# A change to a kernel

A Trainium2 kernel in raw Bass. Each change is traced through the code before it is run; then its result is given, and at the end why.

## The inputs

From the reference program:

~~~python
D_MODEL = 2048
BATCH = 1
SEQ = 256
DEPTH = 1
CHUNK = 64
Q_BLOCK = 128
MIX_WIDTH = D_MODEL
DIFF_HEADS = 4
DIFF_QK_DIM = 128
DIFF_V_DIM = 2 * DIFF_QK_DIM
DIFF_WIDTH = DIFF_HEADS * DIFF_V_DIM
GMLP_CHUNK = 128
GMLP_GROUPS = 8
GMLP_GROUP_DIM = 128
GMLP_WIDTH = GMLP_GROUPS * GMLP_GROUP_DIM
IN_DIM = 3 * DIFF_HEADS * 2 * DIFF_QK_DIM // 2 * 2 // 2 * 1 + 0
IN_DIM = 2 * (DIFF_HEADS * 2 * DIFF_QK_DIM) + DIFF_WIDTH + 2 * GMLP_WIDTH
NUM_BUCKETS = 32
MAX_DISTANCE = 128
FFN_HIDDEN = ((8 * D_MODEL // 3 + 255) // 256) * 256
PLE_DIM = 256
EPS = 1e-6
NEG_INF = -1e30
N_META = 16
POOL_WIDTH = D_MODEL
POOL_WINDOWS = (2, 4, 8, 16)
N_POOL_GROUPS = len(POOL_WINDOWS)
POOL_GROUP = POOL_WIDTH // N_POOL_GROUPS
CONV_WIDTH = D_MODEL
CONV_K = 3
N_BRANCHES = 2
FFN_HIDDEN_2 = ((8 * D_MODEL // 3 + 255) // 256) * 256
IN_PROJ_WIDTH = POOL_WIDTH + 3 * CONV_WIDTH + N_BRANCHES * D_MODEL
_drawn_inputs = setup_inputs
def setup_inputs(seed=0):
    out = dict(first_inputs(seed))
    for name, value in second_inputs(seed + 1).items():
        if name != "x":
            out[name + "_2"] = value
    return out
def setup_inputs(seed=0):
    import zlib
    import numpy as np
    out = dict(_drawn_inputs(seed))
    spreads = {}
    factors = {'lambda_k1': 2.957,
     'lambda_q2': 2.884,
     'gmlp_ln_b': 7.168,
     'norm_mix_g_2': 2.977,
     'b_gate_2': 8.0,
     'pool_scale_2': 30.933,
     'norm_ffn_g_2': 14.984,
     'norm_final_g_2': 7.719}
    for name, (base, spread) in spreads.items():
        noise = np.random.default_rng([zlib.crc32(name.encode()), seed]).standard_normal(out[name].shape)
        drawn = base * np.exp(spread * noise) if base else spread * noise
        out[name] = __import__('jax').numpy.asarray(drawn.astype(out[name].dtype))
    for name, factor in factors.items():
        out[name] = (out[name] * factor).astype(out[name].dtype)
    return out
~~~

## The kernel

This version passes the check below. Parts that the changes do not touch are left out, as marked.

~~~python
import math
from contextlib import ExitStack
import numpy as np
import concourse.bass as bass
from concourse import mybir
ALU = mybir.AluOpType
ACT = mybir.ActivationFunctionType
AXX = mybir.AxisListType.X
F32 = mybir.dt.float32
F32R = mybir.dt.float32r
P = 128
D = 2048
T = 256
META = 16
TM = META + T
KT = D // P
GC = 512
MT = GC // P
HID = 5632
HEADS = 4
CHUNK = 64
EPS = 1e-6
QSCALE = 128 ** -0.5
LAM_INIT = 0.8 - 0.6 * math.exp(-0.3 * 0)
NEG = -1e30
LINE = 512
WINDOWS = (2, 4, 8, 16)
VT0 = META - 2
TV = TM - VT0
RAWS = 4
RING = 4
AHEAD = 3
V1 = {"attn": 0, "ffn": 16, "fin": 32, "mix2": 48, "ffn2": 64, "subln": 80}
V2 = {"bgate": 0, "pscale": 32, "conv": 48}
V1N, V2N = 82, 96
class Segment:
    def __init__(self, name, turns, kinds, pieces, reads, loads, peel=0):
        self.name, self.turns, self.kinds, self.pieces = name, turns, kinds, pieces
        self.reads = reads
        self.loads = loads
        self.peel = peel
        self.per_turn = pieces * len(kinds)
def schedule():
    s = []
    def add(*a, **k):
        s.append(Segment(*a, **k))
    def pair(w, col, row=0):
        return [(w, row, col, 2 * GC), (w, row, col + GC, 2 * GC)]
    add("v", 1, ["v"] * 2, 8, ("A", "token", 0), pair("w_in", 2048))
    add("qk", 2, ["qk"] * 2, 8, ("A", "halves", 0), pair("w_in", 0), peel=2)
    add("g", 1, ["g"] * 2, 8, ("A", "token", 0), pair("w_in", 4096))
    add("u", 1, ["u"] * 2, 8, ("A", "packed", 0), pair("w_in", 3072))
    add("out", 2, ["res_ffn"] * 2, 8, ("B", "halves", 4), pair("w_out", 0), peel=1)
    n = ffn(add, "f1", 12, ("ffn_w1", 0), ("ffn_w3", 0), "ffn_w2", ["part", "part", "res_gate"], "halves")
    add("plup", 1, ["plup"] * 4, 1, ("PT", "halves", 0), [("pl_w_up", 0, GC * g, 0) for g in range(4)])
    add("plgate", 2, ["plgate"] * 2, 8, ("A", "halves", n - 4), pair("pl_w_gate", 0))
    m, n = n, n + 4
    add("ga", 2, ["ga"] * 2, 8, ("B", "wide_halves", m), pair("w_in_2", 8192), peel=1)
    add("u2", 1, ["u2"] * 4, 8, ("B", "wide", m), [("w_in_2", 0, GC * g, 0) for g in range(4)])
    add("pool", 1, ["pool"] * 4, 2, ("A", "halves", n), [("pool_w_2", GC * g, 0, 0) for g in range(4)])
    n += 4
    add("conv", 2, ["cv", "cg", "cb"] * 2, 8, ("B", "conv", m),
        [("w_in_2", 0, c + GC * g, 2 * GC) for g in range(2) for c in (6144, 4096, 2048)])
    add("gbr", 2, ["gbr"] * 2, 8, ("B", "wide_halves", m), pair("w_in_2", 10240))
    add("cout", 2, ["cout"] * 2, 8, ("A", "halves", n), pair("conv_out_w_2", 0))
    n += 4
    add("wo", 2, ["res_ffn2"] * 2, 8, ("B", "halves", n), pair("w_o_2", 0))
    n += 4
    ffn(add, "f2", n + 4, ("w_gate_up_2", 0), ("w_gate_up_2", HID), "w_down_2", ["tpart", "tpart", "tlast"], "token")
    g = p = 0
    for x in s:
        x.g0, x.p0 = g, p
        g += x.turns * len(x.kinds)
        p += x.turns * x.per_turn
    return s, p
def ffn(add, name, n, gate, up, down, kinds, layout):
    src = n - 4
    for c, groups in enumerate((4, 4, 3)):
        first = 4 * GC * c
        add(f"{name}_up{c}", groups, ["gate", "up"], 8, ("A", "halves", src),
            [(gate[0], 0, gate[1] + first, GC), (up[0], 0, up[1] + first, GC)], peel=0 if c else 1)
        add(f"{name}_down{c}", 2, [kinds[c]] * 2, 2 * groups, ("B", layout, n),
            [(down, first, 0, 2 * GC), (down, first, GC, 2 * GC)], peel=2 if c == 2 else 0)
        n += groups
    return n + 4 if kinds[2] == "res_gate" else n
PER = {
# ... lines 87 to 91 left out
MORE = {"res_ffn": 2, "res_ffn2": 2, "part": 1, "res_gate": 1, "gate": 1, "up": 1, "plgate": 3, "ga": 1, "gbr": 1,
        "cg": 1, "cb": 1, "cout": 1, "u2": 2, "cv": 0}
SQUARED = {"res_ffn", "res_ffn2", "plgate"}
SIDE = {
# ... lines 96 to 108 left out
SIDE.setdefault(("u", 0), []).append("layer_norm")
class Tally:
    def __init__(self, sem):
        self.sem, self.n, self.turn, self.per = sem, 0, None, 0
    def mark(self, ins):
        ins.then_inc(self.sem, 1)
        self.n += 1
    def skip(self, k=1):
        self.n += k
    def now(self):
        return self.n if self.turn is None else self.turn * self.per + self.n
def turns_of(eng, seg, tallies, run, lead=0):
    per = [sum(PER.get(kind, (0,) * 5)[i] for kind in seg.kinds) for i in range(5)]
    whole = seg.turns if seg.turns == 1 else min(seg.turns, max(seg.peel, lead))
    for t in range(whole):
        run(t, t)
    left = seg.turns - whole
    if left == 1:
        run(whole, whole)
    elif left > 1:
        start = {i: t.n for i, t in tallies.items()}
        with eng.Fori(whole, seg.turns) as turn:
            for i, t in tallies.items():
                t.turn, t.per, t.n = turn, per[i], start[i] - whole * per[i]
            run(turn, None)
        for i, t in tallies.items():
            moved = t.n - (start[i] - whole * per[i])
            assert moved == per[i], (seg.name, seg.kinds, i, moved, per[i])
            t.turn, t.n = None, start[i] + left * per[i]
def bass_two_blocks(nc, ins, out):
    SEGS, TOTAL = schedule()
    with ExitStack() as ctx:
        def sem(name):
            return ctx.enter_context(nc.semaphore(name))
        def sb(name, shape, dt=F32):
            return ctx.enter_context(nc.sbuf_tensor(name, shape, dt))
        def overlay(**shapes):
            with ExitStack() as own:
                return [own.enter_context(nc.sbuf_tensor(n, s[0], s[1])) if isinstance(s, tuple) else
                        own.enter_context(nc.sbuf_tensor(n, s, F32)) for n, s in shapes.items()]
        raw = sb("raw", [P, RAWS, 4, GC])
        hi = sb("hi", [P, RING, 2, GC], F32R)
        lo = sb("lo", [P, RING, 2, GC], F32R)
        A = sb("A", [P, KT, 2 * T], F32R)
        line, _, = overlay(line=[P, HEADS, LINE], pad_line=[P, 1])
        _, ln_rows = overlay(pad_ln=[P, 4 * 2 * TM], ln_rows=[P, 2, 1024])
        _, qk = overlay(pad_qk=[P, 8 * 2 * TM], qk=[P, 16, T])
        _, xtok = overlay(pad_x=[P, 8 * 2 * TM], xtok=[P, 2, D])
        B = sb("B", [P, KT, 2 * TM], F32R)
        h = sb("h", [P, KT, T])
        pb_copy = sb("pb_copy", [P, MT, T])
        work = sb("work", [P, MT, T])
        ident = sb("ident", [P, P])
        ones = sb("ones", [P, P])
        vec1 = sb("vec1", [P, V1N])
        vec2 = sb("vec2", [P, V2N])
        small = sb("small", [P, 64])
        r_row = sb("r_row", [P, TM])
        r_fin = sb("r_fin", [P, T])
        sumsq = sb("sumsq", [P, 2, T])
        tiny = sb("tiny", [P, 2, TM])
        rstd_meta = sb("rstd_meta", [P, META])
        metaT = sb("metaT", [P, KT, META])
        p_in = sb("p_in", [P, 2, T])
        V, U, Gt, bias, wsT, bs_row, probs, probsT, o_head = overlay(
            V=[P, 2, 1024], U=[P, 8, T], Gt=[P, 2, 1024], bias=[P, HEADS, T], wsT=[P, 8, P], bs_row=[P, 8, P],
            probs=[P, 2, 3 * P], probsT=[P, 3 * P], o_head=[P, 2, T])
        _, relb_in, meta_in, vin1, vin2, relb, onehot, lamv, rb = overlay(
            v_skip=[P, 2048 - 8], relb_in=[32, HEADS], meta_in=[META, D], vin1=[V1N, P], vin2=[V2N, P], relb=[32, HEADS, P],
            onehot=[32, LINE], lamv=[P, 4, P], rb=[P, 2, P])
        _, ws_in = overlay(ws_skip=[P, 2 * 1024 + 2048 + 2048 + 1024 + 1024 + 1024], ws_in=[P, 8, P])
        silu_s, UP, PT = overlay(silu_s=[P, MT, T], UP=[P, KT, T], PT=([P, 2, 2 * T], F32R))
        G1, G2 = overlay(G1=[P, KT, T], G2=[P, KT, T])
        _, win_a, win_b, win_c = overlay(g1_a=[P, KT * T], win_a=[P, MT, TM], win_b=[P, MT, TM], win_c=[P, MT, TM])
        _, cvv, cvg, cvo = overlay(g1_b=[P, KT * T], cvv=[P, MT, TV], cvg=[P, MT, TV], cvo=[P, MT, T])
        _, HT, gfin_row = overlay(silu_b=[P, MT * T], HT=[P, 2, D], gfin_row=[P, D])
        sb("arena", [P, 10900])
        ps = ctx.enter_context(nc.psum_tensor("ps", [P, 8, 512], F32))
        skew = nc.dram_tensor("skewed_lines", [HEADS, P, LINE + 1], F32, kind="Internal").ap()
        raw_landed = [sem(f"raw_landed{i}") for i in range(RAWS)]
        hi_ready, lo_ready, pieces_used = sem("hi_ready"), sem("lo_ready"), sem("pieces_used")
        copied = sem("second_accumulators_copied")
        psum_free = sem("psum_free")
        act_ready = sem("act_ready")
        v_step, s_step = sem("v_step"), sem("s_step")
        to_act, to_dve = sem("to_act"), sem("to_dve")
        v_to_pe, s_to_pe, pe_done = sem("v_to_pe"), sem("s_to_pe"), sem("pe_done")
        consts_set, vecs_landed, early_landed = sem("consts_set"), sem("vecs_landed"), sem("early_landed")
        gmlp_normed = sem("gmlp_normed")
        left_scaled, right_scaled = sem("left_scaled"), sem("right_scaled")
        x_landed = [sem(f"x_landed{i}") for i in range(2)]
        skew_written, bias_landed, late_landed, stored = (
            sem("skew_written"), sem("bias_landed"), sem("late_landed"), sem("stored"))
        NVECS, NEARLY = 9, 9
        block = ctx.enter_context(nc.Block())
        def gain(name, k):
            v, at = (vec1, V1[name]) if name in V1 else (vec2, V2[name])
            return v[:, bass.ds(k + at, 1)]
        def row_of(r, n):
            return r.unsqueeze(1).to_broadcast([P, n, r.shape[1]])
        def some(buf, k, n, a, b):
            return buf[:, bass.ds(k, n), a:b]
        def by_token(x):
            return x.rearrange("p k t -> p t k")
        R = r_row[:, META:TM]
        V8 = V[:, :, :].rearrange("p a (k t) -> p (a k) t", t=T)
        o_sq = tiny[:, :, 0:T]
        r_tok = small[:, 0:2]
        @block.sync
        def _(sp):
            for name, src in (("attn", ins["attn_norm_g"][0]), ("ffn", ins["ffn_norm_g"][0]), ("fin", ins["final_norm_g"]),
                              ("mix2", ins["norm_mix_g_2"]), ("ffn2", ins["norm_ffn_g_2"]), ("subln", ins["subln_g"][0])):
                n = src.shape[0] // P
                sp.dma_start(vin1[V1[name]:V1[name] + n, :], src.rearrange("(k p) -> k p", p=P)).then_inc(vecs_landed, 16)
            sp.dma_start(vin2[0:32, :], ins["b_gate_2"].rearrange("(k p) -> k p", p=P)).then_inc(vecs_landed, 16)
            sp.dma_start(vin2[32:48, :], ins["pool_scale_2"].rearrange("(k p) -> k p", p=P)).then_inc(vecs_landed, 16)
            sp.dma_start(vin2[48:96, :], ins["conv_w_2"].rearrange("c (k p) -> (c k) p", p=P)).then_inc(vecs_landed, 16)
            for c in range(2):
                sp.dma_start(xtok[:, :, c * 1024:(c + 1) * 1024],
                             ins["x"][0].rearrange("(a p) d -> p a d", p=P)[:, :, c * 1024:(c + 1) * 1024]).then_inc(x_landed[c], 16)
            def small_loads():
                sp.dma_start(relb_in[:, :], ins["rel_bias"]).then_inc(early_landed, 16)
                sp.dma_start(onehot[:, :], ins["bucket_onehot"]).then_inc(early_landed, 16)
                sp.dma_start(ws_in[:, :, :], ins["gmlp_ws"][0].rearrange("g i j -> i g j")).then_inc(early_landed, 16)
                sp.dma_start(meta_in[:, :], ins["meta_tokens_2"]).then_inc(early_landed, 16)
                for j, name in enumerate(("lambda_q1", "lambda_k1", "lambda_q2", "lambda_k2")):
                    sp.dma_start(lamv[:, j, :], ins[name].to_broadcast([P, P])).then_inc(early_landed, 16)
                sp.dma_start(p_in[:, :, :], ins["p"][0, 0].rearrange("(a p) d -> p a d", p=P)).then_inc(early_landed, 16)
            def weights(name):
                w = ins[name]
                if name == "pool_w_2":
                    return w.rearrange("g (k p) n -> p (g k) n", p=P)
                return (w[0] if len(w.shape) == 3 else w).rearrange("(k p) n -> p k n", p=P)
# ... lines 242 to 268 left out
        PLUP = next(s for s in SEGS if s.name == "plup")
        def landed(n):
            extra = [sum(16 for u in range(2) if (PLUP.p0 // 2 + u) % RAWS == s) for s in range(RAWS)]
            first = PLUP.p0 // 2
            slot = n % RAWS
            return 16 * (n // RAWS + 1) + (extra[slot] if n >= first else 0)
        @block.gpsimd
        def _(pool):
            pool.memset(ident[:, :], 0.0).then_inc(consts_set, 1)
            pool.memset(ones[:, :], 1.0).then_inc(consts_set, 1)
            pool.wait_ge(consts_set, 2)
            pool.affine_select(out=ident[:, :], in_=ident[:, :], compare_op=ALU.not_equal, fill=1.0,
                               base=0, pattern=[[-1, P]], channel_multiplier=1).then_inc(consts_set, 1)
        def first_tile(seg, turn, g):
            if seg.kinds == ["gate", "up"]:
                return turn * MT
            if "cv" in seg.kinds:
                return turn * 2 * MT + g // 3 * MT
            return (turn * len(seg.kinds) + g) * MT
        def walk(eng, tallies, split, evacuate, side, last):
            at = {"split": AHEAD}
            for seg in SEGS:
                def run(turn, t):
                    base = seg.p0 + (t or 0) * seg.per_turn
                    def split_to(end):
                        while at["split"] < end:
                            n = turn * seg.per_turn + seg.p0 + at["split"]
                            if not isinstance(n, int) or n < TOTAL:
                                split(n, base + at["split"])
                            at["split"] += 1
                    for g, kind in enumerate(seg.kinds):
                        G = turn * len(seg.kinds) + seg.g0 + g
# ... lines 301 to 305 left out
                                def more():
                                    left[0] -= 1
                                    split_to(at["split"] + 1)
# ... lines 309 to 323 left out
        def _(act):
            asked, given, ready = Tally(to_act), Tally(to_dve), Tally(act_ready)
            own, pe_out, pe_in = Tally(s_step), Tally(pe_done), Tally(s_to_pe)
            def wait(tally):
                act.wait_ge(tally.sem, tally.now())
            def wait_alone(tally):
                act.wait_ge(tally.sem, tally.now())
                act.nop(nofuse=True)
            def split(n, slot):
                raw_slot = slot // 2 % RAWS
                if isinstance(n, int):
                    act.wait_ge(raw_landed[raw_slot], landed(n // 2))
                elif slot % 2 == 0 or slot < AHEAD:
                    act.wait_ge(raw_landed[raw_slot], turn_landed(n, slot))
                if not isinstance(n, int) or n >= RING:
                    act.wait_ge(pieces_used, n - RING + 1)
                act.activation(hi[:, slot % RING], raw[:, raw_slot, 2 * (slot % 2):2 * (slot % 2) + 2, :],
                               ACT.Copy).then_inc(hi_ready, 1)
            def turn_landed(n, slot):
                s = slot % (2 * RAWS)
                late = 16 * sum((PLUP.p0 // 2 + u) % RAWS == s // 2 for u in range(2)) if slot > PLUP.p0 else 0
                return (n - s) * (16 // (2 * RAWS)) + 16 + late
            before = [None]
            def copy_second(kind, G, end, b0):
                act.wait_ge(pieces_used, end)
                act.wait_ge(psum_free, G)
                if SQUARED & {kind, before[0]}:
                    wait(ready)
                before[0] = kind
                act.activation(pb_copy[:, :, :], ps[:, b0:b0 + 4, T:2 * T], ACT.Copy).then_inc(copied, 1)
            def high_parts(buf, k, a, src, name, n=MT):
                for i in range(n):
                    last = act.activation(buf[:, bass.ds(k + i, 1), a:a + T], src(i), ACT.Copy, scale=gain(name, k + i))
                return last
            def evacuate(kind, G, end, b0, gi, k, more):
# ... lines 359 to 362 left out
                if kind == "g":
                    act.wait_ge(psum_free, G + 1)
                    x = Gt[:, :, gi * GC:(gi + 1) * GC]
                    given.mark(act.activation(x, x, ACT.Gelu_apprx_tanh))
                    return
# ... lines 368 to 372 left out
                if kind == "u2":
# ... lines 374 to 376 left out
                    wait(asked)
                    given.mark(act.activation(some(A, k, 4, 0, T), work[:, :, :], ACT.Copy))
                    ready.skip()
                    return
# ... lines 381 to 387 left out
                copy_second(kind, G, end, b0)
                if kind not in ("qk", "plup", "pool"):
                    more()
                if kind in ("qk", "part", "plup", "pool"):
                    return
                if kind in ("res_ffn", "res_ffn2"):
# ... lines 394 to 404 left out
                elif kind == "gate":
                    asked.skip()
                    wait_alone(asked)
                    given.mark(act.activation(silu_s[:, :, :], work[:, :, :], ACT.Silu))
                elif kind in ("up", "cb", "cout"):
                    asked.skip()
                    wait_alone(asked)
                    given.mark(act.activation(some(A if kind == "cb" else B, k, 4, 0, T), work[:, :, :], ACT.Copy))
                    ready.skip()
                elif kind == "plgate":
                    act.wait_ge(psum_free, G + 1)
                    given.mark(act.activation(pb_copy[:, :, :], work[:, :, :], ACT.Sigmoid))
                    more()
                    asked.skip()
                    wait_alone(asked)
                    given.mark(act.activation(work[:, :, :], some(h, k, 4, 0, T), ACT.Square))
                    more()
                    asked.skip()
                    wait_alone(asked)
                    given.mark(act.activation(pb_copy[:, :, :], some(h, k, 4, 0, T), ACT.Square))
                    given.mark(high_parts(B, k, META, lambda i: some(h, k + i, 1, 0, T), "mix2"))
                    ready.skip()
                elif kind in ("ga", "gbr"):
                    asked.skip()
                    wait_alone(asked)
                    for i in range(MT):
                        last = act.activation((G1 if kind == "ga" else G2)[:, bass.ds(k + i, 1), :], work[:, i:i + 1, :],
                                              ACT.Sigmoid, bias=gain("bgate", k + i + (0 if kind == "ga" else KT)))
                    given.mark(last)
                else:
                    raise ValueError(kind)
            def rsqrt_start(var, mid, r):
                asked.skip()
                wait(asked)
                own.mark(act.activation(mid, var, ACT.Ln))
                wait(own)
                given.mark(act.activation(r, mid, ACT.Exp, scale=-0.5))
            def side(step, G, more):
                if step == "token_squares":
                    for c in range(2):
                        act.wait_ge(x_landed[c], 16)
                    for a in range(2):
                        for b in range(2):
                            c = 2 * a + b
                            own.mark(act.activation(pb_copy[:, :, :], xtok[:, a, b * 1024:(b + 1) * 1024].rearrange("p (k t) -> p k t", k=4),
                                                    ACT.Square, accum_out=small[:, 2 + c:3 + c]))
                            wait(own)
# ... lines 452 to 463 left out
                elif step == "read_bias":
                    act.wait_ge(skew_written, 16)
                    src = bass.AP(tensor=skew.tensor, offset=P - 1, ap=[[LINE, P], [P * (LINE + 1), HEADS], [1, T]])
                    act.dma_start(bias[:, :, :], src).then_inc(bias_landed, 16)
                elif step == "turn_ws":
                    pe_out.skip()
                    asked.skip()
                    wait(asked)
                    given.mark(act.activation(tiny[:, 0, 0:KT * META], metaT[:, :, :].rearrange("p k t -> p (k t)"), ACT.Square))
                    act.wait_ge(pe_done, pe_out.now())
                    act.dma_start(bs_row[:, :, :].rearrange("p g i -> p (g i)"),
                                  ins["gmlp_b"].rearrange("a g i -> a (g i)").to_broadcast([P, 1024])).then_inc(late_landed, 16)
                    act.dma_start(ln_rows[:, 0, :], ins["gmlp_ln_g"].to_broadcast([P, 1024])).then_inc(late_landed, 16)
                    act.dma_start(ln_rows[:, 1, :], ins["gmlp_ln_b"].to_broadcast([P, 1024])).then_inc(late_landed, 16)
                elif step == "meta_rstd":
                    pe_out.skip()
                    rsqrt_start(tiny[:, 0, 0:META], tiny[:, 1, 0:META], rstd_meta[:, :])
                elif step == "lambda":
                    asked.skip()
# ... lines 483 to 503 left out
                elif step == "split_meta":
                    asked.skip()
                    wait(asked)
                    given.mark(act.activation(B[:, :, 0:META], metaT[:, :, :], ACT.Copy))
                elif step == "ffn_rstd":
                    pe_out.skip()
# ... lines 510 to 526 left out
                else:
                    name, hd = step
                    if name == "scores":
# ... lines 530 to 533 left out
                        for blk, (a, b) in enumerate(((0, P), (P, 3 * P))):
                            for m in range(2):
                                c = 2 * blk + m
                                last = act.activation(probs[:, m, a:b], probs[:, m, a:b], ACT.Exp,
                                                      bias=small[:, 12 + c:13 + c], accum_out=small[:, 16 + c:17 + c])
                        given.mark(last)
                    elif name == "turn":
                        pe_out.skip()
                        wait(pe_out)
                        pe_in.mark(act.activation(probsT[:, :], ps[:, 6, 0:3 * P], ACT.Copy))
                    elif name == "pv":
                        pe_out.skip()
                        asked.skip()
                        wait(asked)
                        pe_in.mark(act.activation(o_sq[:, :, :], o_head[:, :, :], ACT.Square))
                    elif name == "head_norm":
                        pe_out.skip()
# ... lines 551 to 554 left out
                        for i in range(2):
                            last = act.activation(B[:, 2 * hd + i, 0:T], o_head[:, i, :], ACT.Copy, scale=small[:, 20 + i:21 + i])
                        given.mark(last)
                        if hd % 2:
# ... lines 559 to 569 left out
            def last():
                rsqrt_start(small[:, 36:38], small[:, 38:40], r_tok)
                asked.skip()
                wait(asked)
                for a in range(2):
                    act.activation(HT[:, a, D // 2:D], HT[:, a, D // 2:D], ACT.Copy, scale=r_tok[:, a:a + 1]).then_inc(right_scaled, 1)
            walk(act, {1: asked, 2: given, 3: ready}, split, evacuate, side, last)
        @block.vector
        def _(dve):
            own, asked, given, ready = Tally(v_step), Tally(to_act), Tally(to_dve), Tally(act_ready)
            pe_out, pe_in, second = Tally(pe_done), Tally(v_to_pe), Tally(copied)
            def wait(tally):
                dve.wait_ge(tally.sem, tally.now())
            def step(ins):
                own.mark(ins)
                wait(own)
            def hand(ins):
                asked.mark(ins)
            def split(n, slot):
                dve.wait_ge(hi_ready, n + 1)
                if not isinstance(n, int) or n >= RING:
                    dve.wait_ge(pieces_used, n - RING + 1)
                dve.tensor_tensor(lo[:, slot % RING], raw[:, slot // 2 % RAWS, 2 * (slot % 2):2 * (slot % 2) + 2, :],
                                  hi[:, slot % RING], ALU.subtract).then_inc(lo_ready, 1)
            def add_halves(G, b0, to):
                second.skip()
                wait(second)
                wait(given)
                wait(ready)
                dve.tensor_tensor(to, ps[:, b0:b0 + 4, 0:T], pb_copy[:, :, :], ALU.add).then_inc(psum_free, 1)
                dve.wait_ge(psum_free, G + 1)
            def low_parts(buf, k, a, src, name, n=MT):
                for i in range(n):
                    last = dve.scalar_tensor_tensor(out=buf[:, bass.ds(k + i, 1), a + (T if a == 0 else TM):a + (T if a == 0 else TM) + T],
                                                    in0=src(i), scalar=gain(name, k + i), in1=buf[:, bass.ds(k + i, 1), a:a + T],
                                                    op0=ALU.mult, op1=ALU.subtract)
                return last
            def add_squares(src, row):
                step(dve.tensor_reduce(tiny[:, row, 0:T], by_token(src), AXX, ALU.add))
                step(dve.tensor_tensor(sumsq[:, row, :], sumsq[:, row, :], tiny[:, row, 0:T], ALU.add))
            def evacuate(kind, G, end, b0, gi, k, more):
# ... lines 611 to 641 left out
                elif kind == "part":
                    hk = some(h, k, 4, 0, T)
                    add_halves(G, b0, work[:, :, :])
                    step(dve.tensor_tensor(hk, hk, work[:, :, :], ALU.add))
                    more()
                elif kind == "res_gate":
                    hk = some(h, k, 4, 0, T)
                    add_halves(G, b0, work[:, :, :])
                    hand(dve.tensor_tensor(hk, hk, work[:, :, :], ALU.add))
                    more()
                    given.skip()
                    wait(given)
                    ready.mark(dve.tensor_tensor(some(A, k, 4, T, 2 * T), hk, some(A, k, 4, 0, T), ALU.subtract))
                elif kind in ("gate", "ga", "gbr"):
                    add_halves(G, b0, work[:, :, :])
                    hand(dve.tensor_tensor(work[:, :, :], work[:, :, :], Rm, ALU.mult))
                    given.skip()
                    more()
                elif kind in ("up", "cb"):
                    add_halves(G, b0, work[:, :, :])
                    step(dve.tensor_tensor(work[:, :, :], work[:, :, :], Rm, ALU.mult))
                    hand(dve.tensor_tensor(work[:, :, :], work[:, :, :], (silu_s if kind == "up" else cvo)[:, :, :], ALU.mult))
                    more()
                    finish_split(B if kind == "up" else A, k)
                elif kind == "cout":
                    add_halves(G, b0, work[:, :, :])
                    step(dve.tensor_tensor(work[:, :, :], work[:, :, :], some(G2, k, 4, 0, T), ALU.mult))
                    hand(dve.tensor_tensor(work[:, :, :], work[:, :, :], some(G1, k, 4, 0, T), ALU.add))
                    more()
                    finish_split(B, k)
                elif kind == "plup":
                    add_halves(G, b0, UP[:, k:k + 4, :])
                elif kind == "plgate":
                    hk = some(h, k, 4, 0, T)
                    add_halves(G, b0, work[:, :, :])
                    more()
                    given.skip()
# ... lines 679 to 683 left out
                    wait(given)
                    add_squares(work[:, :, :], 0)
                    for i in range(MT):
                        last = dve.tensor_scalar(some(h, k + i, 1, 0, T), some(h, k + i, 1, 0, T), gain("fin", k + i), None, ALU.mult)
# ... lines 688 to 693 left out
                    wait(given)
                    ready.mark(low_parts(B, k, META, lambda i: some(h, k + i, 1, 0, T), "mix2"))
                elif kind == "u2":
                    dve.wait_ge(pieces_used, end)
                    dve.tensor_tensor(win_a[:, :, :], ps[:, b0:b0 + 4, 0:TM], row_of(r_row[:, :], MT), ALU.mult).then_inc(psum_free, 1)
                    dve.wait_ge(psum_free, G + 1)
                    more()
                    w, cur, nxt = WINDOWS[gi], win_a, win_b
                    d = 1
                    while d < w:
                        step(dve.tensor_tensor(nxt[:, :, 2 * d - 1:TM], cur[:, :, 2 * d - 1:TM], cur[:, :, d - 1:TM - d], ALU.add))
                        cur, nxt = nxt, win_c if nxt is win_b else win_b
                        d *= 2
                    wait(given)
                    hand(dve.scalar_tensor_tensor(out=work[:, :, :], in0=cur[:, :, META:TM], scalar=1.0 / w,
                                                  in1=win_a[:, :, META:TM], op0=ALU.mult, op1=ALU.subtract))
                    more()
                    finish_split(A, k)
                elif kind == "pool":
                    add_halves(G, b0, work[:, :, :])
                    for i in range(MT):
                        last = dve.scalar_tensor_tensor(out=G1[:, k + i, :], in0=work[:, i, :], scalar=gain("pscale", k + i),
                                                        in1=G1[:, k + i, :], op0=ALU.mult, op1=ALU.mult)
                    step(last)
                elif kind in ("cv", "cg"):
                    dve.wait_ge(pieces_used, end)
                    to = cvv if kind == "cv" else cvg
                    dve.tensor_tensor(to[:, :, :], ps[:, b0:b0 + 4, 0:TV], row_of(r_row[:, VT0:TM], MT), ALU.mult).then_inc(psum_free, 1)
                    if kind == "cg":
                        dve.wait_ge(psum_free, G + 1)
                        step(dve.tensor_tensor(cvg[:, :, :], cvg[:, :, :], cvv[:, :, :], ALU.mult))
                        more()
                        for tap in range(3):
                            for i in range(MT):
                                c = gain("conv", k + i + tap * KT)
                                x = cvg[:, i, tap:tap + T]
                                last = (dve.tensor_scalar(cvo[:, i, :], x, c, None, ALU.mult) if tap == 0 else
# ... lines 731 to 744 left out
            def times_gain(gi):
                dve.wait_ge(late_landed, 64)
                x = HT[:, :, bass.ds(gi * GC, GC)]
                dve.tensor_tensor(x, x, row_of(gfin_row[:, bass.ds(gi * GC, GC)], 2), ALU.mult)
            def finish_split(buf, k):
                given.skip()
                wait(given)
                ready.mark(dve.tensor_tensor(some(buf, k, 4, T, 2 * T), work[:, :, :], some(buf, k, 4, 0, T), ALU.subtract))
            def rsqrt(var, mid, r, src, scale, meanwhile=lambda: None):
                hand(dve.tensor_scalar(var, src, scale, EPS, ALU.mult, ALU.add))
                dve.wait_ge(to_act, asked.now())
                meanwhile()
                given.skip()
                wait(given)
                step(dve.tensor_tensor(mid, r, r, ALU.mult))
                step(dve.tensor_tensor(mid, mid, var, ALU.mult))
                step(dve.tensor_scalar(mid, mid, -0.5, 1.5, ALU.mult, ALU.add))
                return dve.tensor_tensor(r, r, mid, ALU.mult)
            def side(what, G, more):
# ... lines 764 to 782 left out
                elif what == "read_bias":
                    dve.wait_ge(bias_landed, 16)
                    step(dve.memset(bias[0:CHUNK, :, P + CHUNK:2 * P], NEG))
                elif what == "turn_ws":
                    pe_out.skip()
                    wait(pe_out)
                    step(dve.tensor_copy(wsT[:, :, :], ps[:, 2:4, :].rearrange("p b (g i) -> p (b g) i", i=P)))
                    step(dve.memset(wsT[CHUNK:P, :, 0:CHUNK], 0.0))
                    hand(dve.tensor_copy(metaT[:, :, :], ps[:, 6, 0:KT * META].rearrange("p (k t) -> p k t", k=KT)))
                    given.skip()
                elif what == "meta_rstd":
                    wait(given)
                    pe_in.mark(dve.tensor_reduce(tiny[:, 1, 0:META], tiny[:, 0, 0:KT * META].rearrange("p (k t) -> p t k", k=KT),
                                                 AXX, ALU.add))
                    pe_out.skip()
                    wait(pe_out)
                    step(rsqrt(tiny[:, 0, 0:META], tiny[:, 1, 0:META], rstd_meta[:, :], ps[:, 7, 0:META], 1.0 / D))
                    pe_in.mark(dve.tensor_copy(r_row[:, 0:META], rstd_meta[:, :]))
                elif what == "lambda":
                    for j in range(2):
# ... lines 803 to 809 left out
                elif what == "layer_norm":
                    wait(given)
                    stats = r_fin[:, :]
                    for a in range(2):
                        for b in range(2):
                            last = dve.bn_stats(stats[:, 12 * a + 6 * b:12 * a + 6 * b + 6], Gt[:, a, b * GC:(b + 1) * GC])
                        step(last)
                    for a in range(2):
# ... lines 818 to 821 left out
                    for a in range(2):
                        last = dve.tensor_scalar(Gt[:, a, :], Gt[:, a, :], small[:, 26 + 2 * a:27 + 2 * a], small[:, 32 + a:33 + a],
                                                 ALU.subtract, ALU.mult)
                    step(last)
                    more()
                    step(dve.tensor_tensor(Gt[:, :, :], Gt[:, :, :], row_of(ln_rows[:, 0, :], 2), ALU.mult))
                    more()
                    dve.tensor_tensor(Gt[:, :, :], Gt[:, :, :], row_of(ln_rows[:, 1, :], 2), ALU.add).then_inc(gmlp_normed, 1)
                elif what == "spatial":
                    for c in range(2):
                        pe_out.skip()
                        wait(pe_out)
                        last = dve.tensor_tensor(
                            V8[:, 4 * c:4 * c + 4, :].rearrange("p g (n i) -> p g n i", n=2),
                            ps[:, 2 + 4 * c:4 + 4 * c, :].rearrange("p b (g n i) -> p (b g) n i", g=2, n=2),
                            bs_row[:, 4 * c:4 * c + 4, :].unsqueeze(2).to_broadcast([P, 4, 2, P]), ALU.add)
                    pe_in.mark(last)
                elif what == "gate_mix":
# ... lines 840 to 857 left out
                elif what == "split_meta":
                    dve.wait_ge(pieces_used, PLUP.p0)
                    hand(dve.tensor_tensor(metaT[:, :, :], metaT[:, :, :], vec1[:, V1["mix2"]:V1["mix2"] + KT].unsqueeze(2)
                                           .to_broadcast([P, KT, META]), ALU.mult))
                    given.skip()
                    wait(given)
                    step(dve.tensor_tensor(B[:, :, TM:TM + META], metaT[:, :, :], B[:, :, 0:META], ALU.subtract))
                elif what == "ffn_rstd":
                    b = 4 * ((G + 1) % 2)
# ... lines 867 to 887 left out
                else:
                    name, hd = what
                    if name == "scores":
                        pe_out.skip()
                        wait(pe_out)
                        for m in range(2):
                            dve.scalar_tensor_tensor(out=probs[:, m, 0:P], in0=ps[:, 2 + m, 0:P], scalar=QSCALE,
                                                     in1=bias[:, hd, P:2 * P], op0=ALU.mult, op1=ALU.add)
                            last = dve.scalar_tensor_tensor(out=probs[:, m, P:3 * P], in0=ps[:, 2 + m, P:3 * P], scalar=QSCALE,
                                                            in1=bias[:, hd, :], op0=ALU.mult, op1=ALU.add)
                        step(last)
                        dve.tensor_reduce(small[:, 12:14], probs[:, :, 0:P], AXX, ALU.max, negate=True)
                        hand(dve.tensor_reduce(small[:, 14:16], probs[:, :, P:3 * P], AXX, ALU.max, negate=True))
                        more()
                        given.skip()
# ... lines 903 to 905 left out
                        for blk, (a, b) in enumerate(((0, P), (P, 3 * P))):
                            last = dve.tensor_scalar(probs[:, 1, a:b], probs[:, 1, a:b], small[:, 53 + 2 * blk:54 + 2 * blk], None,
                                                     ALU.mult)
                        step(last)
                        for blk, (a, b) in enumerate(((0, P), (P, 3 * P))):
                            last = dve.scalar_tensor_tensor(out=probs[:, 0, a:b], in0=probs[:, 0, a:b],
                                                            scalar=small[:, 22 + 2 * blk:23 + 2 * blk], in1=probs[:, 1, a:b],
                                                            op0=ALU.mult, op1=ALU.add)
                        pe_in.mark(last)
                    elif name == "turn":
                        pe_out.skip()
                    elif name == "pv":
                        pe_out.skip()
                        wait(pe_out)
                        hand(dve.tensor_copy(o_head[:, :, :], ps[:, 7, :].rearrange("p (e t) -> p e t", e=2)))
                    elif name == "head_norm":
                        pe_out.skip()
# ... lines 923 to 925 left out
                        step(rsqrt(tiny[:, 0, 0:T], tiny[:, 1, 0:T], r_fin[:, :], tiny[:, 1, 0:T], 1.0 / 256, more))
                        hand(dve.tensor_tensor(o_head[:, :, :], o_head[:, :, :], row_of(r_fin[:, :], 2), ALU.mult))
                        given.skip()
                        wait(given)
                        for i in range(2):
                            last = dve.scalar_tensor_tensor(out=B[:, 2 * hd + i, T:2 * T], in0=o_head[:, i, :],
                                                            scalar=small[:, 20 + i:21 + i], in1=B[:, 2 * hd + i, 0:T],
                                                            op0=ALU.mult, op1=ALU.subtract)
# ... lines 934 to 943 left out
            def x_low(c):
                given.skip()
                wait(given)
                ready.mark(low_parts(A, 4 * c, 0, lambda i: h[:, 4 * c + i:4 * c + i + 1, :], "attn"))
# ... lines 948 to 955 left out
            def last():
                wait(given)
                step(dve.tensor_reduce(small[:, 58:60], small[:, 40:48].rearrange("p (a g) -> p a g", a=2), AXX, ALU.add))
                hand(rsqrt(small[:, 36:38], small[:, 38:40], r_tok, small[:, 58:60], 1.0 / D, lambda: times_gain(MT - 1)))
                dve.wait_ge(to_act, asked.now())
                for a in range(2):
                    dve.tensor_scalar(HT[:, a, 0:D // 2], HT[:, a, 0:D // 2], r_tok[:, a:a + 1], None,
                                      ALU.mult).then_inc(left_scaled, 1)
            walk(dve, {0: own, 1: asked, 2: given, 3: ready, 4: second}, split, evacuate, side, last)
        @block.tensor
        def _(pe):
            done, v_in, s_in = Tally(pe_done), Tally(v_to_pe), Tally(s_to_pe)
            def wait(tally):
                pe.wait_ge(tally.sem, tally.now())
            pe.wait_ge(consts_set, 3)
            pe.wait_ge(vecs_landed, 16 * NVECS)
            pe.transpose(ps[:, 7, 0:V1N], vin1[:, :], ident[0:V1N, 0:V1N])
            done.mark(pe.transpose(ps[:, 7, P:P + V2N], vin2[:, :], ident[0:V2N, 0:V2N]))
            for k in range(KT):
                if k % 8 == 0:
                    pe.wait_ge(x_landed[k // 8], 16)
                if k == KT - 2:
                    v_in.skip()
                    wait(v_in)
                for a in range(2):
                    last = pe.transpose(ps[:, k // 2, (k % 2) * T + a * P:(k % 2) * T + (a + 1) * P],
                                        xtok[:, a, k * P:(k + 1) * P], ident[:, :])
                if k % 4 == 3:
                    done.mark(last)
            def high(slot, kk, m):
                return hi[:, slot % RING, kk, m * P:(m + 1) * P]
            def low(slot, kk, m):
                return lo[:, slot % RING, kk, m * P:(m + 1) * P]
            def piece(seg, g, j, slot, b0, gi):
                buf, layout, _ = seg.reads
                X = {"A": A, "B": B, "PT": PT}[buf]
                for kk in range(2):
                    k = 2 * j + kk + (4 * g if seg.name == "pool" else 0)
                    first = j == 0 and kk == 0
                    final = j == seg.pieces - 1 and kk == 1
                    if layout == "token":
                        for a in range(2):
                            Xh, Xl = X[:, k, a * P:(a + 1) * P], X[:, k, T + a * P:T + (a + 1) * P]
                            to = ps[:, b0 + a, :]
                            pe.matmul(to, Xh, hi[:, slot % RING, kk, :], start=first, stop=False)
                            pe.matmul(to, Xh, lo[:, slot % RING, kk, :], start=False, stop=False)
                            last = pe.matmul(to, Xl, hi[:, slot % RING, kk, :], start=False, stop=final)
                        continue
                    for m in range(MT):
                        Wh, Wl = high(slot, kk, m), low(slot, kk, m)
                        if layout in ("halves", "wide_halves") or (layout == "conv" and seg.kinds[g] == "cb"):
                            if layout == "halves":
                                Xh, both, to = X[:, k, 0:T], X[:, k, 0:2 * T], ps[:, b0 + m, :]
                            else:
                                Xh = X[:, k, META:TM]
                                both = X[:, k, :].rearrange("p (s t) -> p s t", s=2)[:, :, META:TM]
                                to = ps[:, b0 + m, :].rearrange("p (s t) -> p s t", s=2)
                            pe.matmul(to, Wh, both, start=first, stop=False)
                            last = pe.matmul(ps[:, b0 + m, 0:T], Wl, Xh, start=False, stop=final)
                        elif layout == "packed":
                            Xh, Xl = X[:, k, 0:T], X[:, k, T:2 * T]
                            to = ps[:, b0 + m // 2, (m % 2) * T:(m % 2 + 1) * T]
                            pe.matmul(to, Wh, Xh, start=first and m % 2 == 0, stop=False, skip_group_check=True)
                            pe.matmul(to, Wh, Xl, start=False, stop=False, skip_group_check=True)
                            last = pe.matmul(to, Wl, Xh, start=False, stop=final, skip_group_check=True)
                        else:
                            t0 = 0 if layout == "wide" else VT0
                            Xh, Xl = X[:, k, t0:TM], X[:, k, TM + t0:2 * TM]
                            to = ps[:, b0 + m, 0:TM - t0]
                            pe.matmul(to, Wh, Xh, start=first, stop=False)
                            pe.matmul(to, Wh, Xl, start=False, stop=False)
                            last = pe.matmul(to, Wl, Xh, start=False, stop=final)
                last.then_inc(pieces_used, 1)
            def side(seg, what, G):
                if what in ("token_squares", "token_rstd", "read_bias", "lambda", "gate_mix", "split_meta"):
                    pass
                elif what == "lines":
                    v_in.skip()
                    wait(v_in)
                    pe.wait_ge(to_act, 4)
                    for hd in range(HEADS):
                        last = pe.matmul(ps[:, (2, 3, 6, 7)[hd], :], relb[:, hd, :], onehot[:, :], start=True, stop=True)
                    done.mark(last)
                elif what == "row_rstd":
                    v_in.skip()
                    wait(v_in)
                    s_in.skip()
                    wait(s_in)
                    for a in range(2):
                        last = pe.matmul(ps[:, 3, a * P:(a + 1) * P], rb[:, a, :], ident[:, :], start=True, stop=True)
                    done.mark(last)
                elif what == "turn_ws":
                    v_in.skip()
                    wait(v_in)
                    for g in range(8):
                        pe.transpose(ps[:, 2 + g // 4, (g % 4) * P:(g % 4 + 1) * P], ws_in[:, g, :], ident[:, :])
                    for k in range(KT):
                        last = pe.transpose(ps[:, 6, k * META:(k + 1) * META], meta_in[:, k * P:(k + 1) * P], ident[0:META, 0:META])
                    done.mark(last)
                elif what == "meta_rstd":
                    v_in.skip()
                    wait(v_in)
                    done.mark(pe.matmul(ps[:, 7, 0:META], ones[:, :], tiny[:, 1, 0:META], start=True, stop=True))
                    v_in.skip()
                elif what == "layer_norm":
                    pass
                elif what == "spatial":
                    pe.wait_ge(gmlp_normed, 1)
                    pe.wait_ge(act_ready, 6)
                    for c in range(2):
                        for g in range(4):
                            for n in range(2):
                                gg = 4 * c + g
                                last = pe.matmul(ps[:, 2 + 4 * c + g // 2, ((g % 2) * 2 + n) * P:((g % 2) * 2 + n + 1) * P],
                                                 Gt[:, n, gg * P:(gg + 1) * P], wsT[:, gg, :], start=True, stop=True)
                        done.mark(last)
                    v_in.skip()
# ... lines 1073 to 1099 left out
                elif isinstance(what, tuple):
                    name, hd = what
                    if name == "scores":
# ... lines 1103 to 1105 left out
                        for m in range(2):
                            q, kk = qk[:, 2 * hd + m, :], qk[:, 8 + 2 * hd + m, :]
                            pe.matmul(ps[:, 2 + m, 0:P], q[:, 0:P], kk[:, 0:P], start=True, stop=True)
                            last = pe.matmul(ps[:, 2 + m, P:3 * P], q[:, P:T], kk[:, 0:T], start=True, stop=True)
                        done.mark(last)
                        v_in.skip()
                    elif name == "turn":
                        wait(v_in)
                        for j in range(3):
                            last = pe.transpose(ps[:, 6, j * P:(j + 1) * P], probs[:, 0, j * P:(j + 1) * P], ident[:, :])
                        done.mark(last)
                    elif name == "pv":
                        s_in.skip()
                        wait(s_in)
                        for e in range(2):
                            c = hd * 256 + e * P
                            pe.matmul(ps[:, 7, e * T:(e + 1) * T], V[:, 0, c:c + P], probsT[:, 0:T], start=True, stop=False)
                            last = pe.matmul(ps[:, 7, e * T + P:(e + 1) * T], V[:, 1, c:c + P], probsT[:, T:3 * P],
                                             start=False, stop=True)
                        done.mark(last)
# ... lines 1126 to 1132 left out
            for seg in SEGS:
                def run(turn, t):
                    for g, kind in enumerate(seg.kinds):
                        G = turn * len(seg.kinds) + seg.g0 + g
# ... lines 1137 to 1139 left out
                        elif not isinstance(G, int) or G >= 2:
                            pe.wait_ge(psum_free, G - 1)
                        if t == 0 and g == 0 and seg.name == "qk":
                            wait(v_in)
                            wait(s_in)
# ... lines 1145 to 1156 left out
def bucket_onehot():
    rel = np.arange(LINE) - (T - 1)
    n = np.abs(rel)
    large = 8 + (np.log(np.maximum(n, 1).astype(np.float32) / np.float32(8)) / np.float32(math.log(16)) * np.float32(8)).astype(np.int32)
    bucket = np.where(rel > 0, 16, 0) + np.where(n < 8, n, np.minimum(large, 15))
    return (bucket[None, :] == np.arange(32)[:, None]).astype(np.float32)
_INS = ["x", "p", "w_in", "w_out", "attn_norm_g", "ffn_norm_g", "final_norm_g", "lambda_q1", "lambda_k1", "lambda_q2",
# ... lines 1164 to 1166 left out
def kernel(**inputs):
# ... lines 1168 to 1171 left out
    for name in _INS + ["bucket_onehot"]:
        a = np.ascontiguousarray(inputs[name]) if name in inputs else bucket_onehot()
        arrays[f"in_{name}_dram"] = a
        ins[name] = nc.dram_tensor(f"in_{name}_dram", a.shape, mybir.dt.from_np(a.dtype), kind="ExternalInput").ap()
    out = nc.dram_tensor("out_dram", (1, T, D), F32, kind="ExternalOutput").ap()
# ... lines 1177 to 1180 left out
~~~

## The check

Each version is built for the chip and then run in the instruction-level simulator with its race detector on. The run must end, and the outputs must be finite and agree with the reference within bounds. A version can fail by a data race, a semaphore race, a deadlock, NaN or inf, wrong values, a read of memory that it has not written, or a refusal by the build. The simulator fills memory that was never written with NaN and refuses most reads of bytes that still belong to an earlier tile. The race detector takes semaphore waits and drains, with what follows from them, as order. Queue order serves between TensorE's matmuls and transposes, except in the row-tile case below; on another engine it does not order a compute instruction's write after an earlier compute instruction's read, whatever the distance. It also counts as data races, when nothing orders them, two engines on one PSUM bank and 32-partition quadrant, reads included; two matmuls from different row tiles of one tiling mode into one bank and quadrant; and two Pool instructions in which different Q7 cores both read or both write the same 16 partitions, the cores being counted from each operand's start partition. A wait on an engine's compute instruction covers its earlier compute instructions. Most reads of SBUF or PSUM bytes last written under another tensor's name are refused, padding included.

## Change 1, to the kernel above

~~~diff
--- before.py
+++ after.py
@@ -26,6 +26,7 @@
 LINE = 512
 WINDOWS = (2, 4, 8, 16)
 VT0 = META - 2
+BROW = 576
 TV = TM - VT0
 RAWS = 4
 RING = 4
@@ -151,10 +152,10 @@
         lo = sb("lo", [P, RING, 2, GC], F32R)
         A = sb("A", [P, KT, 2 * T], F32R)
         line, _, = overlay(line=[P, HEADS, LINE], pad_line=[P, 1])
-        _, ln_rows = overlay(pad_ln=[P, 4 * 2 * TM], ln_rows=[P, 2, 1024])
-        _, qk = overlay(pad_qk=[P, 8 * 2 * TM], qk=[P, 16, T])
-        _, xtok = overlay(pad_x=[P, 8 * 2 * TM], xtok=[P, 2, D])
-        B = sb("B", [P, KT, 2 * TM], F32R)
+        _, ln_rows = overlay(pad_ln=[P, 4 * BROW], ln_rows=[P, 2, 1024])
+        _, qk = overlay(pad_qk=[P, 8 * BROW], qk=[P, 16, T])
+        _, xtok = overlay(pad_x=[P, 8 * BROW], xtok=[P, 2, D])
+        B = sb("B", [P, KT, BROW], F32R)
         h = sb("h", [P, KT, T])
         pb_copy = sb("pb_copy", [P, MT, T])
         work = sb("work", [P, MT, T])
@@ -170,9 +171,10 @@
         rstd_meta = sb("rstd_meta", [P, META])
         metaT = sb("metaT", [P, KT, META])
         p_in = sb("p_in", [P, 2, T])
-        V, U, Gt, bias, wsT, bs_row, probs, probsT, o_head = overlay(
+        V, U, Gt, bias, wsT, bs_row, probs, probsT = overlay(
             V=[P, 2, 1024], U=[P, 8, T], Gt=[P, 2, 1024], bias=[P, HEADS, T], wsT=[P, 8, P], bs_row=[P, 8, P],
-            probs=[P, 2, 3 * P], probsT=[P, 3 * P], o_head=[P, 2, T])
+            probs=[P, 2, 3 * P], probsT=[P, 3 * P])
+        o_head = work[:, 0:2, :]
         _, relb_in, meta_in, vin1, vin2, relb, onehot, lamv, rb = overlay(
             v_skip=[P, 2048 - 8], relb_in=[32, HEADS], meta_in=[META, D], vin1=[V1N, P], vin2=[V2N, P], relb=[32, HEADS, P],
             onehot=[32, LINE], lamv=[P, 4, P], rb=[P, 2, P])
@@ -182,7 +184,7 @@
         _, win_a, win_b, win_c = overlay(g1_a=[P, KT * T], win_a=[P, MT, TM], win_b=[P, MT, TM], win_c=[P, MT, TM])
         _, cvv, cvg, cvo = overlay(g1_b=[P, KT * T], cvv=[P, MT, TV], cvg=[P, MT, TV], cvo=[P, MT, T])
         _, HT, gfin_row = overlay(silu_b=[P, MT * T], HT=[P, 2, D], gfin_row=[P, D])
-        sb("arena", [P, 10900])
+        sb("arena", [P, 10368])
         ps = ctx.enter_context(nc.psum_tensor("ps", [P, 8, 512], F32))
         skew = nc.dram_tensor("skewed_lines", [HEADS, P, LINE + 1], F32, kind="Internal").ap()
         raw_landed = [sem(f"raw_landed{i}") for i in range(RAWS)]
@@ -1008,7 +1010,7 @@
                                 Xh, both, to = X[:, k, 0:T], X[:, k, 0:2 * T], ps[:, b0 + m, :]
                             else:
                                 Xh = X[:, k, META:TM]
-                                both = X[:, k, :].rearrange("p (s t) -> p s t", s=2)[:, :, META:TM]
+                                both = X[:, k, 0:2 * TM].rearrange("p (s t) -> p s t", s=2)[:, :, META:TM]
                                 to = ps[:, b0 + m, :].rearrange("p (s t) -> p s t", s=2)
                             pe.matmul(to, Wh, both, start=first, stop=False)
                             last = pe.matmul(ps[:, b0 + m, 0:T], Wl, Xh, start=False, stop=final)
~~~

### Trace

1. The hunks, in order.
- A constant `BROW = 576` is added.
- `ln_rows`, `qk` and `xtok` move, because their pads become 4, 8 and 8 times `BROW`. B becomes `[P, KT, BROW]`, so its row grows from 2*TM = 544 to 576 words.
- `o_head` leaves the arena overlay and becomes `work[:, 0:2, :]`.
- `arena` shrinks from 10900 to 10368 words.
- In `piece`, the wide_halves (and "cb") moving operand is cut to `X[:, k, 0:2 * TM]` before it is split in two.
- No semaphore, PSUM bank or count changes.

2. Space. B grows by 16 * 32 = 512 words (2048 bytes) per partition, and the arena gives up 532 words (2128 bytes). The sum falls by 80 bytes, so the total does not exceed that of the fitting version.

3. Does every overlay still lie inside the smaller arena?
- V 2048, U 2048, Gt 2048, bias 1024, wsT 1024, bs_row 1024, probs 768, probsT 384: 10368 words, exactly the arena.
- ws_in: 9216 + 1024 = 10240.
- The v_skip group: 2040 + 8 (relb_in, at most, with rounding) + 2048 + 128 + 128 + 512 + 512 + 512 + 256 = 6144.
- silu_s, UP, PT: 1024 + 4096 + 1024 = 6144. G1, G2: 8192.
- win: 4096 + 3 * 1088 = 7360. cv: 4096 + 1032 + 1032 + 1024 = 7184. HT group: 1024 + 4096 + 2048 = 7168.

All fit. `o_head` was the last name of its overlay, so no other offset in the arena moves.

4. Overlays on B, whose size is now 9216 words. `line` takes 0 to 2048. `ln_rows` takes 2304 to 4352. `qk` and `xtok` take 4608 to 8704. All end inside B, and `h` behind it is not touched.

5. Do the overlays meet other B rows than before? Rows now start at 576k. `line` spans rows 0 to 3 (row 3 starts at 1728), and before also rows 0 to 3 (1632). `ln_rows` spans rows 4 to 7 (row 7 starts at 4032, before 3808). `qk` starts exactly at row 8. It ends at 8704, inside row 15 (8640 to 9216); before it ended at 8448 inside row 15 (8160 to 8704). So the set of rows under each overlay is the same. The finer alignment inside rows shifts, which matters only if some row is written while part of an overlay in it is still wanted.

6. Is such a row written early? `head_norm` writes `B[:, 2 * hd + i, 0:T]` and the low half at T:2T, rows 0 to 7, ending at 7*576 + 512 = 4544. That is below 4608, so the q/k of later heads are safe. Rows 4 and 5 belong to head 2 and rows 6 and 7 to head 3; these lie on `ln_rows`, read by `layer_norm`. The order of head 2 against `layer_norm` rests on SIDE, which is left out. Per row, though, row 4 covers the start of `ln_rows` in both versions and head 2 is the first writer in both, so the change moves no writer ahead. Rows 8 to 15 wait on `gate_mix`, which is left out in part. It needs the product of `spatial`, which writes V8 over V. PE's `spatial` waits `act_ready, 6`.

7. The pad columns 544 to 575 of a row: does anything read them? Printed B readers use 0:T, 0:2*T, META:TM, TM+t0:2*TM and the new 0:2*TM. Printed writers use a + T or a + TM with a = 0 or META, ending at META + TM + T = 544, and 0:META and TM:TM+META in `split_meta`. For the changed operand, two runs start at 16 and 288, 256 long, so the highest word is 543. Those words are written by the `high_parts`/`low_parts` pair with a = META: 16 to 271 high, 288 to 543 low. Without the cut, 576/2 = 288 would have split wrongly; with it the step between halves is 272, as the low parts are stored. The slice is contiguous, so the split is expressible. The pad is never read in the printed lines.

8. The same line serves only B: `ga`, `gbr` and "cb" all name "B". A keeps its 512-word rows under `halves`. Every other printed use of B gives explicit columns.

9. `o_head` as a view of `work`. `o_head[:, :, :]` and `o_head[:, i, :]` slice a slice, as `r_tok` and `stats` already do. Shape [P, 2, 256] F32 is unchanged. The first write is DVE `tensor_copy(o_head[:, :, :], ps[:, 7, :]...)` in "pv"; the ACT reads follow `hand`/`wait(asked)`. The bytes are read under the name `work` and were written under it.

10. Does `work` have another user while heads run? In printed code `work` is written by part, res_gate, gate, ga, gbr, up, cb, cout, plgate, u2 and pool. All belong to segments after "out", so after all heads. The evacuations of v, qk, g and u on DVE, and of res_ffn, are left out in part; nothing is assumed of them. Printed ACT code for "g" works on Gt, and "qk" on ACT only copies into `pb_copy`. `token_squares` uses `pb_copy`, not `work`. No printed line touches `work` before the first "pv".

11. After the last head: DVE's low-part read of `o_head` must precede the next DVE write of `work`, and queue order does not settle a write after a read on that engine. That next write is presumably the res_ffn one. `spatial` on PE waits `act_ready, 6`. Four marks come from `x_low` (c = 0 to 3); ACT's `if hd % 2:` in head_norm points to one mark per pair of heads, the other two, although the mark itself is unprinted. DVE then waits `pe_out` in "spatial", behind that PE wait. Independently, `add_halves` carries `wait(given)` and `wait(ready)` before its write. ACT's reads of `o_head` end in `given.mark(last)`, which DVE waits for in head_norm.

12. Inside one head and between heads, the accesses to `o_head` are the same instructions under the same waits; only the address changed. Square reads `o_head`, marks `s_to_pe`, and DVE's multiply by r_fin comes after the norm's exchange with ACT. Head hd+1's copy from bank 7 follows `wait(pe_out)`, with the ACT reads of head hd already waited for through `given`.

13. Operand rules. F32R and F32 words stay 4-byte aligned, and partitions come from dim 0 alone. The moving operand is still 2 * 256 = 512 columns, within the one-bank limit that the Trainium skill's PSUM page gives.

14. Weighing. Space, offsets, row width and the cut operand all agree. The riskiest new access is the "pv" write into `work` and its release to the later evacuations; `wait(ready)` in `add_halves` and PE's `act_ready, 6` close it as far as the lines are printed. What remains is an unseen use of `work` among the v, qk, g or u evacuations, which would show as a race or as wrong values. The forecast is a pass.

Verdict before the run: it passes the check (chance of passing: 86 in 100).

### Result

The version passed the check. It also gave the right result on a Trainium2 chip.

## Why change 1 passed

A near version was refused by the build:

~~~text
AssertionError: ran out of SBUF while allocating tensor o_head (dt.float32[128, 2, 256]); need 2048B, have 128B (base=229216, top=229344)
  line 1178, in kernel: bass_two_blocks(nc, ins, out)
  line 174, in bass_two_blocks: V, U, Gt, bias, wsT, bs_row, probs, probsT, o_head = overlay(
  line 149, in overlay: own.enter_context(nc.sbuf_tensor(n, s, F32)) for n, s in shapes.items()]
~~~

From that version to this one:

~~~diff
--- before.py
+++ after.py
@@ -153,7 +153,7 @@
         A = sb("A", [P, KT, 2 * T], F32R)
         line, _, = overlay(line=[P, HEADS, LINE], pad_line=[P, 1])
-        _, ln_rows = overlay(pad_ln=[P, 4 * 2 * TM], ln_rows=[P, 2, 1024])
-        _, qk = overlay(pad_qk=[P, 8 * 2 * TM], qk=[P, 16, T])
-        _, xtok = overlay(pad_x=[P, 8 * 2 * TM], xtok=[P, 2, D])
+        _, ln_rows = overlay(pad_ln=[P, 4 * BROW], ln_rows=[P, 2, 1024])
+        _, qk = overlay(pad_qk=[P, 8 * BROW], qk=[P, 16, T])
+        _, xtok = overlay(pad_x=[P, 8 * BROW], xtok=[P, 2, D])
         B = sb("B", [P, KT, BROW], F32R)
         h = sb("h", [P, KT, T])
@@ -172,7 +172,8 @@
         metaT = sb("metaT", [P, KT, META])
         p_in = sb("p_in", [P, 2, T])
-        V, U, Gt, bias, wsT, bs_row, probs, probsT, o_head = overlay(
+        V, U, Gt, bias, wsT, bs_row, probs, probsT = overlay(
             V=[P, 2, 1024], U=[P, 8, T], Gt=[P, 2, 1024], bias=[P, HEADS, T], wsT=[P, 8, P], bs_row=[P, 8, P],
-            probs=[P, 2, 3 * P], probsT=[P, 3 * P], o_head=[P, 2, T])
+            probs=[P, 2, 3 * P], probsT=[P, 3 * P])
+        o_head = work[:, 0:2, :]
         _, relb_in, meta_in, vin1, vin2, relb, onehot, lamv, rb = overlay(
             v_skip=[P, 2048 - 8], relb_in=[32, HEADS], meta_in=[META, D], vin1=[V1N, P], vin2=[V2N, P], relb=[32, HEADS, P],
@@ -184,5 +185,5 @@
         _, cvv, cvg, cvo = overlay(g1_b=[P, KT * T], cvv=[P, MT, TV], cvg=[P, MT, TV], cvo=[P, MT, T])
         _, HT, gfin_row = overlay(silu_b=[P, MT * T], HT=[P, 2, D], gfin_row=[P, D])
-        sb("arena", [P, 10900])
+        sb("arena", [P, 10368])
         ps = ctx.enter_context(nc.psum_tensor("ps", [P, 8, 512], F32))
         skew = nc.dram_tensor("skewed_lines", [HEADS, P, LINE + 1], F32, kind="Internal").ap()
~~~

The easiest place to break is the space in SBUF. B grows by 16 * 32 = 512 words, 2048 bytes per partition.

The near version has B at `BROW` but keeps `o_head=[P, 2, T]` in the overlay. Its message gives base 229216, top 229344 and a need of 2048 bytes. The eight earlier names take 10368 words, 41472 bytes, so the overlay starts at 187744 and 128 bytes remain. `sb("arena", [P, 10900])`, 43600 bytes from that same start, would end at 231344 and not fit either (not run alone).

`o_head = work[:, 0:2, :]` takes the 2048 bytes out of the overlay, and `sb("arena", [P, 10368])` makes the reservation exactly the size of the eight names, ending at 229216. The deciding rule, that an allocation must end below the top, comes from the message.

The shared bytes are safe on the printed lines. No printed evacuation writes `work` before the segment "out", which reads the B rows that the heads fill. `add_halves` waits on `given` and `ready` before it writes `work`. The operand `X[:, k, 0:2 * TM]` keeps the halves 272 words apart, where the rows store them; no printed line reads the 32 pad words.

The trace in hindsight. The forecast was right. Steps 2 and 3 decided it: 2048 bytes added, 2128 given up, a net 80, and eight names of exactly 10368 words. The message confirms this: the old layout had 48 bytes to spare, the new one 128. Step 7's list of B readers leaves out `t0:TM` and `0:META`, which also end before the pad.

Step 12 names only ACT's reads before the next "pv" copy. DVE's own low-part read has to be complete by then too; what covers it rests in part on left-out lines.

Steps 6, 10 and 11 rested on left-out lines: SIDE, the v, qk, g, u and res_ffn evacuations on DVE, and the `ready` marks in `head_norm`. Step 11's "presumably" is a guess. The pass settles for the simulator that no unseen line there conflicts with `work`.

To carry over. When a buffer's row is padded in a nearly full SBUF and a scratch tile is moved onto another buffer to pay for it, add up the bytes of both the overlay and its reservation, then check that the borrowed buffer has no other writer during the scratch tile's life and that every whole-row view is cut back to the data.
